# A change to a kernel

A Trainium2 kernel in raw Bass. Each change is traced through the code before it is run; then its result is given, and at the end why.

## The inputs

From the reference program:

~~~python
D_MODEL = 1024
BATCH = 1
SEQ = 512
DEPTH = 1
DEC_BATCH = 8
DEC_SEQ = 4
PAST_LEN = 4096
PAGE_SIZE = 128
D_MIX = D_MODEL
D_MLSTM = D_MIX // 2
MH = 4
DH = D_MLSTM // MH
D_S5 = D_MIX // 4
S5_CH = 16
S5_G = D_S5 // S5_CH
S5_P = 64
D_CONV = D_MIX - D_MLSTM - D_S5
CONV_W = 3
D_FF = ((8 * D_MODEL // 3 + 127) // 128) * 128
CHUNK = 64
EPS = 1e-6
SPLIT_SIZES = (D_MLSTM, D_MLSTM, D_MLSTM, D_MLSTM, MH, MH, D_S5, D_CONV, D_CONV, D_CONV)
PROJ_W = sum(SPLIT_SIZES)
kernel_name = "hymba_style_mlstm_s5_shortconv_macaron"
_drawn_inputs = setup_inputs
def setup_inputs(seed: int = 0) -> dict:
    key = jax.random.key(seed)
    ks = jax.random.split(key, 32)
    f32 = jnp.float32
    nrm = lambda k, shp, s: jax.random.normal(k, shp, f32) * s
    L = DEPTH
    a_im = jnp.broadcast_to(jnp.pi * jnp.arange(S5_P, dtype=f32), (L, S5_G, S5_P))
    fg_base = jnp.broadcast_to(jnp.linspace(3.0, 6.0, MH, dtype=f32), (L, MH))
    return {
        "x_prompt": nrm(ks[0], (BATCH, SEQ, D_MODEL), 1.0),
        "x_sample": nrm(ks[1], (DEC_BATCH, DEC_SEQ, D_MODEL), 1.0),
        "state_mlstm_C": nrm(ks[2], (L, DEC_BATCH, MH, DH, DH), 0.1),
        "state_mlstm_n": nrm(ks[3], (L, DEC_BATCH, MH, DH), 0.1),
        "state_mlstm_m": nrm(ks[4], (L, DEC_BATCH, MH), 0.5),
        "state_s5_re": nrm(ks[5], (L, DEC_BATCH, S5_G, S5_P), 0.5),
        "state_s5_im": nrm(ks[6], (L, DEC_BATCH, S5_G, S5_P), 0.5),
        "state_conv": nrm(ks[7], (L, DEC_BATCH, CONV_W - 1, D_CONV), 1.0),
        "ffn1_w1": nrm(ks[8], (L, D_MODEL, D_FF), D_MODEL ** -0.5),
        "ffn1_w3": nrm(ks[9], (L, D_MODEL, D_FF), D_MODEL ** -0.5),
        "ffn1_w2": nrm(ks[10], (L, D_FF, D_MODEL), D_FF ** -0.5),
        "ffn2_w1": nrm(ks[11], (L, D_MODEL, D_FF), D_MODEL ** -0.5),
        "ffn2_w3": nrm(ks[12], (L, D_MODEL, D_FF), D_MODEL ** -0.5),
        "ffn2_w2": nrm(ks[13], (L, D_FF, D_MODEL), D_FF ** -0.5),
        "norm_g": 1.0 + nrm(ks[14], (L, 6, D_MODEL), 0.02),
        "w_in": nrm(ks[15], (L, D_MODEL, PROJ_W), D_MODEL ** -0.5),
        "ig_bias": nrm(ks[16], (L, MH), 0.1),
        "fg_bias": fg_base + nrm(ks[17], (L, MH), 0.1),
        "s5_a_re": -0.5 + nrm(ks[18], (L, S5_G, S5_P), 0.01),
        "s5_a_im": a_im + nrm(ks[19], (L, S5_G, S5_P), 0.01),
        "s5_log_dt": jax.random.uniform(ks[20], (L, S5_G), f32, math.log(0.001), math.log(0.1)),
        "s5_b_re": nrm(ks[21], (L, S5_G, S5_P, S5_CH), (2 * S5_CH) ** -0.5),
        "s5_b_im": nrm(ks[22], (L, S5_G, S5_P, S5_CH), (2 * S5_CH) ** -0.5),
        "s5_c_re": nrm(ks[23], (L, S5_G, S5_CH, S5_P), (2 * S5_P) ** -0.5),
        "s5_c_im": nrm(ks[24], (L, S5_G, S5_CH, S5_P), (2 * S5_P) ** -0.5),
        "s5_d": nrm(ks[25], (L, D_S5), 1.0),
        "w_glu": nrm(ks[26], (L, D_S5, D_S5), D_S5 ** -0.5),
        "conv_w": nrm(ks[27], (L, CONV_W, D_CONV), CONV_W ** -0.5),
        "mix_g": 1.0 + nrm(ks[28], (L, D_MIX), 0.02),
        "w_out": nrm(ks[29], (L, D_MIX, D_MODEL), D_MIX ** -0.5),
    }
def setup_inputs(seed=0):
    import zlib
    import numpy as np
    out = dict(_drawn_inputs(seed))
    spreads = {}
    factors = {}
    for name, (base, spread) in spreads.items():
        noise = np.random.default_rng([zlib.crc32(name.encode()), seed]).standard_normal(out[name].shape)
        drawn = base * np.exp(spread * noise) if base else spread * noise
        out[name] = __import__('jax').numpy.asarray(drawn.astype(out[name].dtype))
    for name, factor in factors.items():
        out[name] = (out[name] * factor).astype(out[name].dtype)
    return out
~~~

## The kernel

This version passes the check below. Parts that the changes do not touch are left out, as marked.

~~~python
from contextlib import ExitStack
import numpy as np
import concourse.bass as bass
from concourse import mybir
F32 = mybir.dt.float32
F32R = mybir.dt.float32r
I32 = mybir.dt.int32
ALU = mybir.AluOpType
ACT = mybir.ActivationFunctionType
P = 128
D_MODEL, SEQ, DEC_BATCH, DEC_SEQ = 1024, 512, 8, 4
MH, DH, S5_G, S5_P, S5_CH, D_CONV, CONV_W = 4, 128, 16, 64, 16, 256, 3
D_FF = 2816
EPS = 1e-6
TS = DEC_BATCH * DEC_SEQ
T = SEQ + TS
HALF = T // 2
KD = D_MODEL // P
FT = D_FF // P
PARTS = (8, 8, 6)
assert sum(PARTS) == FT
UNIT = KD * P
NT = SEQ // P
NTT = NT + 1
LAST = T - P
SJ = S5_G * S5_P // P
CH = SEQ // 2
WBLK = [sum(SEQ - P * i for i in range(j)) for j in range(NT + 1)]
WCOL = WBLK[NT] + P
BIG = 3.0e38
MAGIC = 12582912.0
M_GATE, M_U, M_Q, M_K, M_V, M_CG, M_HC, M_BG, M_O, M_END = 0, 1, 3, 7, 11, 15, 17, 19, 21, 25
FFN_UNITS = 2 * FT + KD * len(PARTS)
MIX_BASE = FFN_UNITS
OUT_BASE = MIX_BASE + M_END
FFN2_BASE = OUT_BASE + KD
PRM = {}
# ... lines 38 to 43 left out
NPRM = _at
CST = {}
# ... lines 46 to 49 left out
NCST = _at
NCST2 = MH * P + CH
PI_BELOW = 3.1415925
# ... lines 53 to 55 left out
def build(nc, A):
    with ExitStack() as ctx:
# ... lines 58 to 64 left out
        def sem(name):
            return ctx.enter_context(nc.semaphore(name))
        ps = ctx.enter_context(nc.psum_tensor("ps", [P, 8, 512], F32))
        psf = ps[:].rearrange("p b c -> p (b c)")
        x = sb("x", [P, KD, T])
        xh = sb("xh", [P, KD, T], F32R)
        xl = sb("xl", [P, KD, T], F32R)
# ... lines 72 to 74 left out
        act_t = sb("act_t", [P, 2, T])
# ... lines 76 to 84 left out
        stat = sb("stat", [P, 64])
# ... lines 86 to 107 left out
        V_AT = used[0]
# ... lines 109 to 132 left out
        acc = sb("acc", [P, T], at=mbc_at)
# ... lines 134 to 150 left out
        norm_g = prm_["norm_g"].rearrange("p (n k) -> p n k", n=6)
# ... lines 152 to 158 left out
        R_G, R_F, R_E, R_B, R_GM, R_M, R_KEEP, R_BND = range(8)
        R_IN = 24
# ... lines 161 to 165 left out
        def row(r, a=0, b=T):
            return rows[0:MH, r, a:b]
# ... lines 168 to 174 left out
        xh_ready = sem("xh_ready")
        xl_ready = sem("xl_ready")
# ... lines 177 to 184 left out
        ysq_used = sem("ysq_used")
        xsq_ready = sem("xsq_ready")
        xsq_used = sem("xsq_used")
        x_new = sem("x_new")
        stat_done = sem("stat_done")
        var_ready = sem("var_ready")
        std_ready = sem("std_ready")
# ... lines 192 to 200 left out
        dve_chain = sem("dve_chain")
# ... lines 202 to 249 left out
        OUTS_N = [0]
# ... lines 251 to 255 left out
            def ffn(f, u0):
                w13, w2 = A[f"w13_{f}"], A[f"w2_{f}"]
                k0 = 0
                for n in PARTS:
                    first = 1 if f == 0 and k0 == 0 else 0
                    with spe.Fori(first, n) as i:
                        for c in range(2):
                            load(u0 + 2 * i + c, (u0 + c) % 2, w13[2 * k0 + 2 * i + c])
                    u0 += 2 * n
                    with spe.Fori(0, KD // 2) as i:
                        for c in range(2):
                            load(u0 + 2 * i + c, (u0 + c) % 2, w2[2 * i + c, :, k0 * P:(k0 + n) * P], n * P)
                    u0 += KD
                    k0 += n
# ... lines 270 to 318 left out
        def _(act):
            cnt = {"norm": 0, "xs": 0, "xf": 0, "bc": 0, "e": 0, "sq": 0}
            def split(u, par, half, cols=UNIT):
                act.wait_ge(raw_full[par], 16 * (half + 1))
                act.wait_ge(unit_used, u + 1)
                nc.scalar.copy(wh[par][:, 0:cols], raw[par][:, 0:cols]).then_inc(hi_done, 1)
            def silu(hm, s):
                act.wait_ge(a_ready, hm + 1)
                nc.scalar.activation(act_t[:, s], act_t[:, s], ACT.Silu).then_inc(silu_ready, 1)
            def hidden_hi(hm, s, mi):
                act.wait_ge(h_ready, hm + 3)
                nc.scalar.copy(hh[:, mi, :], dve_t[:, s]).then_inc(h_hi, 1)
            def down_evac(m, s, yb, qb, last):
                if last:
                    act.wait_ge(y_evac, yb + m + 3)
                    act.wait_ge(ysq_used, qb + m + 1)
                    nc.scalar.activation(act_t[:, s], y[:, m, :], ACT.Square).then_inc(ysq_ready, 1)
            def angles(n):
                for _ in range(n):
                    j = cnt["e"]
                    cnt["e"] += 1
                    act.wait_ge(ang_ready, j + 1)
                    nc.scalar.activation(ei[:, j], angd[:, j], ACT.Sin, scale=2 * PI_BELOW).then_inc(e_sin, 1)
                    nc.scalar.activation(er[:, j], angd[:, j], ACT.Sin, scale=PI_BELOW).then_inc(e_sin, 1)
                    act.wait_ge(e_sin, 3 * j + 2)
                    nc.scalar.activation(er[:, j], er[:, j], ACT.Square).then_inc(e_sin, 1)
            def ffn(f, u0, hb, yb, qb, before):
                prev = before
                for p, n in enumerate(PARTS):
                    last = p == len(PARTS) - 1
                    if f == 0 and p:
                        angles(2)
                    half = lambda c: (u0 + c) // 2
                    split(u0, u0 % 2, half(0))
                    prev[0]()
                    split(u0 + 1, (u0 + 1) % 2, half(1))
                    prev[1]()
                    split(u0 + 2, u0 % 2, half(2))
                    if p == 0:
                        scales_out()
                    silu(hb, 0)
                    split(u0 + 3, (u0 + 1) % 2, half(3))
                    hidden_hi(hb, 0, 0)
                    with act.Fori(1, n // 2) as i:
                        for c in range(4):
                            split(u0 + 4 * i + c, (u0 + c) % 2, (u0 + c) // 2 + 2 * i)
                            mi, s = 2 * i - 1 + c // 2, (c // 2 + 1) % 2
                            if c % 2:
                                hidden_hi(hb + mi, s, mi)
                            else:
                                silu(hb + mi, s)
                    u1 = u0 + 2 * n
                    if f == 0 and p:
                        angles(2)
                    split(u1, u1 % 2, u1 // 2, n * P)
                    silu(hb + n - 1, 1)
                    split(u1 + 1, (u1 + 1) % 2, (u1 + 1) // 2, n * P)
                    hidden_hi(hb + n - 1, 1, n - 1)
                    if last:
                        sqrt_table()
                    with act.Fori(1, KD // 2) as i:
                        for c in range(2):
                            split(u1 + 2 * i + c, (u1 + c) % 2, (u1 + c) // 2 + i, n * P)
                            down_evac(2 * i - 2 + c, c, yb, qb, last)
                    prev = [lambda yb=yb, last=last: down_evac(6, 0, yb, qb, last),
                            lambda yb=yb, last=last: down_evac(7, 1, yb, qb, last)]
                    u0 = u1 + KD
                    hb += n
                    yb += KD
                return prev
            def sqrt_table():
                nc.scalar.activation(stat[0:1, 62:63], stat[0:1, 62:63], ACT.Sqrt)
            def root(w=NTT):
                n = cnt["norm"]
                cnt["norm"] += 1
                act.wait_ge(var_ready, n + 1)
                nc.scalar.activation(stat[:, 8:8 + w], stat[:, 0:w], ACT.Sqrt).then_inc(std_ready, 1)
# ... lines 396 to 408 left out
            def pre_norm(n_x):
                for kk in range(KD):
                    if n_x is None:
                        square(x[:, kk], lambda: act.wait_ge(x_in[kk // 2], 16))
                    else:
                        square(x[:, kk], lambda: act.wait_ge(x_new, n_x + kk + 1))
                root()
                for kk in range(KD):
                    hi_part(kk)
            def inputs(g, ready):
                for kk in range(KD):
                    ready(kk)
                    nc.scalar.activation(xh[:, kk], x[:, kk], ACT.Copy, scale=norm_g[:, g, kk:kk + 1]).then_inc(xh_ready, 1)
                    cnt["xs"] += 1
                    square(x[:, kk], lambda: None)
                root()
            def scales_out():
                cnt["bc"] += 1
                act.wait_ge(bc_done, cnt["norm"])
                nc.scalar.copy(bcs[:], psf[:, 6 * 512:6 * 512 + T]).then_inc(bc_evac, 1)
            def x_loaded(kk):
                if kk == 0:
                    act.wait_ge(gain_in, 16)
                    act.wait_ge(split_done, 2)
                    sqrt_table()
                act.wait_ge(x_in[kk // 2], 16)
            tail = ffn(0, 0, 0, 0, 0, [lambda: None, lambda: inputs(0, x_loaded)])
            def mix_split(i):
                u = MIX_BASE + i
                split(u, u % 2, u // 2)
            mix_split(0)
            tail[0]()
            mix_split(1)
            tail[1]()
            root()
            pre_norm(0)
            def evac(i, dst, func=ACT.Copy, scale=1.0):
                act.wait_ge(unit_used, MIX_BASE + i + 3)
                b = 2 * (i % 2)
                nc.scalar.activation(halves(dst), pair(b), func, scale=scale).then_inc(t_evac, 1)
            def tile(i):
                if i == M_GATE:
# ... lines 451 to 552 left out
            for h in range(MH + 1):
# ... lines 554 to 556 left out
                if h < MH:
                    square(mbc[:, h], lambda: act.wait_ge(hso_ready, h + 1))
            def out_sq(m):
                act.wait_ge(y_evac, 24 + m + 3)
                act.wait_ge(ysq_used, KD + m + 1)
                act.wait_ge(xsq_used, cnt["sq"])
                nc.scalar.activation(act_t[:, m % 2], y[:, m], ACT.Square).then_inc(ysq_ready, 1)
            for m in range(2, KD):
                u = OUT_BASE + m
                split(u, u % 2, u // 2)
                out_sq(m - 2)
            def before_ffn2():
                out_sq(7)
                root()
                inputs(4, lambda kk: act.wait_ge(x_new, KD + kk + 1))
            tail = ffn(1, FFN2_BASE, FT, 32, 2 * KD, [lambda: out_sq(6), before_ffn2])
            tail[0]()
            tail[1]()
            root()
        @block.vector
        def _(dve):
            V = nc.vector
            chain = [0]
            def link(ins):
                chain[0] += 1
                ins.then_inc(dve_chain, 1)
                dve.wait_ge(dve_chain, chain[0])
            def note(ins):
                chain[0] += 1
                ins.then_inc(dve_chain, 1)
            def settle():
                dve.wait_ge(dve_chain, chain[0])
            cnt = {"norm": 0, "xs": 0, "bc": 0}
            def lo_part(u, par, cols=UNIT):
                dve.wait_ge(hi_done, u + 1)
                V.tensor_tensor(wl[par][:, 0:cols], raw[par][:, 0:cols], wh[par][:, 0:cols].bitcast(F32),
                                ALU.subtract).then_inc(split_done, 1)
            def up_first(hm, s, u):
                dve.wait_ge(unit_used, u + 3)
                dve.wait_ge(h_ready, hm + 1)
                V.tensor_tensor(halves(act_t[:, s]), pair(4 * s), halves(bcs[:]), ALU.mult).then_inc(a_ready, 1)
            def up_second(hm, s, u, mi):
                dve.wait_ge(silu_ready, hm + 1)
                dve.wait_ge(unit_used, u + 3)
                V.tensor_tensor(halves(dve_t[:, s]), pair(4 * s + 2), halves(act_t[:, s]), ALU.mult).then_inc(h_ready, 1)
                dve.wait_ge(h_hi, hm + 1)
                V.tensor_tensor(hl[:, mi, :], dve_t[:, s], hh[:, mi, :].bitcast(F32), ALU.subtract).then_inc(h_lo, 1)
            def down_evac(m, s, yb, qb, u, p, last, banks):
                dve.wait_ge(unit_used, u + 3)
                if p == 0:
                    V.tensor_copy(halves(y[:, m, :]), pair(banks)).then_inc(y_evac, 1)
                else:
                    dve.wait_ge(y_evac, yb + m - KD + 3)
                    V.tensor_tensor(halves(y[:, m, :]), pair(banks), halves(y[:, m, :]), ALU.add).then_inc(y_evac, 1)
                if last:
                    dve.wait_ge(ysq_ready, qb + m + 1)
                    dve.wait_ge(ysq_used, qb + m + 2)
                    V.tensor_tensor(acc[:], acc[:], act_t[:, s], ALU.add).then_inc(ysq_used, 1)
            def ffn(f, u0, hb, yb, qb, before, between=lambda p, n: None):
                prev = before
                for p, n in enumerate(PARTS):
                    last = p == len(PARTS) - 1
                    lo_part(u0, u0 % 2)
                    prev[0]()
                    lo_part(u0 + 1, (u0 + 1) % 2)
                    prev[1]()
                    lo_part(u0 + 2, u0 % 2)
                    if p == 0:
                        cnt["bc"] += 1
                        dve.wait_ge(bc_evac, cnt["bc"])
                    up_first(hb, 0, u0)
                    between(p, 0)
                    lo_part(u0 + 3, (u0 + 1) % 2)
                    up_second(hb, 0, u0 + 1, 0)
                    between(p, 1)
                    with dve.Fori(1, n // 2) as i:
                        for c in range(4):
                            lo_part(u0 + 4 * i + c, (u0 + c) % 2)
                            mi, s = 2 * i - 1 + c // 2, (c // 2 + 1) % 2
                            if c % 2:
                                up_second(hb + mi, s, u0 + 2 * mi + 1, mi)
                            else:
                                up_first(hb + mi, s, u0 + 2 * mi)
                    u1 = u0 + 2 * n
                    lo_part(u1, u1 % 2, n * P)
                    up_first(hb + n - 1, 1, u1 - 2)
                    between(p, 2)
                    lo_part(u1 + 1, (u1 + 1) % 2, n * P)
                    up_second(hb + n - 1, 1, u1 - 1, n - 1)
                    between(p, 3)
                    with dve.Fori(1, KD // 2) as i:
                        for c in range(2):
                            lo_part(u1 + 2 * i + c, (u1 + c) % 2, n * P)
                            m = 2 * i - 2 + c
                            down_evac(m, c, yb, qb, u1 + m, p, last, 2 * c)
                    prev = [lambda yb=yb, p=p, last=last, u1=u1: down_evac(6, 0, yb, qb, u1 + 6, p, last, 0),
                            lambda yb=yb, p=p, last=last, u1=u1: down_evac(7, 1, yb, qb, u1 + 7, p, last, 2)]
                    u0 = u1 + KD
                    hb += n
                    yb += KD
                return prev
            def scale_col(bank, width):
                n = cnt["norm"]
                cnt["norm"] += 1
                dve.wait_ge(stat_done, n + 1)
                V.tensor_scalar(stat[:, 0:NTT], ps[:, bank, 0:NTT], 1.0 / width, EPS, ALU.mult, ALU.add).then_inc(var_ready, 1)
                dve.wait_ge(std_ready, n + 1)
                V.reciprocal(stat[:, 16:16 + NTT], stat[:, 8:8 + NTT]).then_inc(rcol_ready, 1)
                dve.wait_ge(bc_done, n + 1)
            def lo_of(kk, e):
                dve.wait_ge(xh_ready, e + 1)
                V.tensor_tensor(xl[:, kk], dve_t[:, e % 2], xh[:, kk].bitcast(F32), ALU.subtract).then_inc(xl_ready, 1)
            def scaled(tiles):
                last = None
                for kk, write in tiles:
                    e = cnt["xs"]
                    cnt["xs"] += 1
                    if e >= 2:
                        dve.wait_ge(xh_ready, e - 1)
                        dve.wait_ge(xl_ready, e - 1)
                    write(dve_t[:, e % 2])
                    if last:
                        lo_of(*last)
                    last = (kk, e)
                lo_of(*last)
            def pre_norm(g):
                scale_col(3, D_MODEL)
                bc = psf[:, 6 * 512:6 * 512 + T]
                def write(kk):
                    return lambda out: V.scalar_tensor_tensor(out, x[:, kk], norm_g[:, g, kk:kk + 1], bc, ALU.mult,
                                                              ALU.mult).then_inc(xf_ready, 1)
                scaled([(kk, write(kk)) for kk in range(KD)])
            def inputs(g, ready):
                for kk in range(KD):
                    ready(kk)
                    dve.wait_ge(xh_ready, cnt["xs"] + 1)
                    V.scalar_tensor_tensor(xl[:, kk], x[:, kk], norm_g[:, g, kk:kk + 1], xh[:, kk].bitcast(F32), ALU.mult,
                                           ALU.subtract).then_inc(xl_ready, 1)
                    cnt["xs"] += 1
                token_scale(7, D_MODEL, R_IN)
            def token_scale(bank, width, at):
                n = cnt["norm"]
                cnt["norm"] += 1
                dve.wait_ge(stat_done, n + 1)
                V.tensor_scalar(stat[:, 0:NTT], ps[:, bank, 0:NTT], 1.0 / width, EPS, ALU.mult, ALU.add).then_inc(var_ready, 1)
                dve.wait_ge(std_ready, n + 1)
                r_in = stat[:, at:at + NTT]
                V.reciprocal(r_in, stat[:, 8:8 + NTT]).then_inc(rcol_ready, 1)
                dve.wait_ge(rcol_ready, n + 1)
                link(V.scalar_tensor_tensor(stat[:, at + 8:at + 8 + NTT], r_in, 1.0 / D_MODEL, r_in, ALU.mult, ALU.mult))
            def ffn_scale(bank):
                n = cnt["norm"]
                cnt["norm"] += 1
                dve.wait_ge(stat_done, n + 1)
                link(V.tensor_tensor(stat[:, 0:NTT], ps[:, bank, 0:NTT], stat[:, R_IN + 8:R_IN + 8 + NTT], ALU.mult))
                V.tensor_scalar(stat[:, 0:NTT], stat[:, 0:NTT], 1.0, EPS, ALU.mult, ALU.add).then_inc(var_ready, 1)
                dve.wait_ge(std_ready, n + 1)
                link(V.reciprocal(stat[:, 8:8 + NTT], stat[:, 8:8 + NTT]))
                V.tensor_tensor(stat[:, 16:16 + NTT], stat[:, 8:8 + NTT], stat[:, R_IN:R_IN + NTT], ALU.mult)\
                    .then_inc(rcol_ready, 1)
                dve.wait_ge(bc_done, n + 1)
            def post_norm(g, scale):
                scale()
                bc = psf[:, 4 * 512:4 * 512 + T]
                for kk in range(KD + 1):
                    if kk < KD:
                        note(V.tensor_tensor(y[:, kk], y[:, kk], bc, ALU.mult))
                        done = chain[0]
                    if kk:
                        dve.wait_ge(dve_chain, before)
                        V.scalar_tensor_tensor(x[:, kk - 1], y[:, kk - 1], gpost[:, g, kk - 1:kk], x[:, kk - 1],
                                               ALU.mult, ALU.add).then_inc(x_new, 1)
                    before = done
            V.memset(stat[:, 62:64], 0.0).then_inc(split_done, 2)
            V.memset(stat[:, 57:58], 0.0).then_inc(unit_used, 2)
            V.memset(stat[:, 58:59], 0.0).then_inc(h_ready, 2)
            V.memset(stat[:, 59:60], 0.0).then_inc(y_evac, 2)
            V.memset(stat[:, 60:61], 0.0).then_inc(ysq_used, 2)
            note(V.memset(acc[:], 0.0))
            note(V.memset(cbd[:], 0.0))
            def par(r):
                return s5p[:, r, :]
            def exp_to(out, src):
                link(V.tensor_scalar(par(S0), src, LOG2E, MAGIC, ALU.mult, ALU.add))
                link(V.tensor_scalar(par(S0), par(S0), -MAGIC, None, ALU.add))
                link(V.tensor_scalar(par(S0), par(S0), -126.0, 127.0, ALU.max, ALU.min))
                link(V.scalar_tensor_tensor(par(S1), par(S0), -LN2_HI, src, ALU.mult, ALU.add))
                link(V.scalar_tensor_tensor(par(S1), par(S0), -LN2_LO, par(S1), ALU.mult, ALU.add))
                link(V.tensor_scalar(par(S2), par(S1), 1.0 / 5040, None, ALU.mult))
                for c in (720, 120, 24, 6, 2, 1):
                    link(V.scalar_tensor_tensor(par(S2), par(S2), 1.0 / c, par(S1), ALU.add, ALU.mult))
                link(V.tensor_scalar(par(S3).bitcast(I32), par(S0), 127.0, 8388608.0, ALU.add, ALU.mult))
                link(V.scalar_tensor_tensor(out, par(S2), 1.0, par(S3), ALU.add, ALU.mult))
            def reduce(out, src, parts):
                link(V.scalar_tensor_tensor(out, par(S0), -parts[0], src, ALU.mult, ALU.add))
                for c in parts[1:]:
                    link(V.scalar_tensor_tensor(out, par(S0), -c, out, ALU.mult, ALU.add))
            a_im = prm_["a_im"]
            def s5_scalars(p, n):
                if p:
                    return
                if n == 0:
                    dve.wait_ge(prm_in, 32)
                    settle()
                    note(V.tensor_scalar(gpost[:, 0], norm_g[:, 1], 0.5, None, ALU.mult))
                    note(V.tensor_scalar(gpost[:, 1], norm_g[:, 3], 1.0, None, ALU.mult))
                    note(V.tensor_scalar(gpost[:, 2], norm_g[:, 5], 0.5, None, ALU.mult))
                    link(V.tensor_scalar(par(LRE), prm_["a_re"], -1e-4, None, ALU.min))
                    exp_to(par(DT), prm_["log_dt"])
                elif n == 1:
                    link(V.tensor_tensor(par(THETA), a_im, par(DT), ALU.mult))
                    link(V.tensor_tensor(par(S4), par(LRE), par(DT), ALU.mult))
                    exp_to(par(MAG), par(S4))
                elif n == 2:
                    link(V.tensor_scalar(par(S0), par(THETA), INV_2PI, MAGIC, ALU.mult, ALU.add))
                    link(V.tensor_scalar(par(S0), par(S0), -MAGIC, None, ALU.add))
                    reduce(par(S4), par(THETA), (C1, C2, C3))
                    link(V.tensor_scalar(par(FF), par(S4), INV_2PI, None, ALU.mult))
                    link(V.tensor_scalar(par(S0), par(FF), 4096.0, MAGIC, ALU.mult, ALU.add))
                    link(V.tensor_scalar(par(FHI), par(S0), -MAGIC, 1.0 / 4096, ALU.add, ALU.mult))
                    link(V.tensor_copy(par(S0), par(FHI)))
                    reduce(par(S5), par(S4), (C1, C2, C3))
                    link(V.tensor_scalar(par(FLO), par(S5), INV_2PI, None, ALU.mult))
                else:
                    link(V.tensor_tensor(par(S0), par(LRE), par(LRE), ALU.mult))
                    link(V.tensor_tensor(par(S1), a_im, a_im, ALU.mult))
                    link(V.tensor_tensor(par(S0), par(S0), par(S1), ALU.add))
                    V.reciprocal(par(IDEN), par(S0)).then_inc(s5_par, 1)
            def x_loaded(kk):
                if kk == 0:
                    dve.wait_ge(gain_in, 16)
                dve.wait_ge(x_in[kk // 2], 16)
            tail = ffn(0, 0, 0, 0, 0, [lambda: None, lambda: inputs(0, x_loaded)], s5_scalars)
            lo_part(MIX_BASE, MIX_BASE % 2)
            tail[0]()
            lo_part(MIX_BASE + 1, (MIX_BASE + 1) % 2)
            tail[1]()
            post_norm(0, lambda: ffn_scale(6))
            pre_norm(2)
            def gate(s):
# ... lines 797 to 936 left out
                def write(out):
                    V.scalar_tensor_tensor(out[:, 0:SEQ], src[:, 0:SEQ], g, ps[:, bank, :], ALU.mult, ALU.mult).then_inc(dve_chain, 1)
                    chain[0] += 1
                    V.scalar_tensor_tensor(out[:, SEQ:T], src[:, SEQ:T], g, ps[:, 6, 8:8 + TS], ALU.mult, ALU.mult)\
                     .then_inc(dve_chain, 1)
                    chain[0] += 1
                    settle()
                    V.memset(stat[:, 55:56], 0.0).then_inc(xf_ready, 1)
# ... lines 945 to 1013 left out
            link(V.memset(acc[:], 0.0))
            def out_evac(m):
                dve.wait_ge(unit_used, OUT_BASE + m + 3)
                V.tensor_copy(halves(y[:, m]), pair(2 * (m % 2))).then_inc(y_evac, 1)
                dve.wait_ge(ysq_ready, KD + m + 1)
                dve.wait_ge(ysq_used, KD + m + 2)
                V.tensor_tensor(acc[:], acc[:], act_t[:, m % 2], ALU.add).then_inc(ysq_used, 1)
            for m in range(2, KD):
                u = OUT_BASE + m
                lo_part(u, u % 2)
                out_evac(m - 2)
            def before_ffn2():
                out_evac(7)
                post_norm(1, lambda: scale_col(6, D_MODEL))
                note(V.memset(acc[:], 0.0))
                inputs(4, lambda kk: None)
            tail = ffn(1, FFN2_BASE, FT, 32, 2 * KD, [lambda: out_evac(6), before_ffn2])
            tail[0]()
            tail[1]()
            post_norm(2, lambda: ffn_scale(6))
        @block.gpsimd
        def _(pool):
            G = nc.gpsimd
            chain = [0]
            def link(ins):
                chain[0] += 1
                ins.then_inc(pool_chain, 1)
                pool.wait_ge(pool_chain, chain[0])
            def note(ins):
                chain[0] += 1
                ins.then_inc(pool_chain, 1)
            def settle():
                pool.wait_ge(pool_chain, chain[0])
            def signal(s_):
                settle()
                G.memset(stat[:, 61:62], 0.0).then_inc(s_, 1)
            def par(r):
                return s5p[:, r, :]
            def madd(out, src, a, b):
                return G.tensor_scalar(out, src, a, b, ALU.mult, ALU.add)
            pool.wait_ge(prm_in, 32)
            pool.wait_ge(s5_par, 1)
            tp = tpos
            for j in range(SJ):
# ... lines 1058 to 1069 left out
            for j in range(SJ):
                pool.wait_ge(e_sin, 3 * j + 3)
                note(madd(er[:, j], er[:, j], -2.0, 1.0))
            settle()
# ... lines 1074 to 1102 left out
                note(madd(cbd[a, 2, :, c], c_re[a], 1.0, 0.0))
                note(madd(cbd[a, 3, :, c], c_im[a], -1.0, 0.0))
            signal(f_ready)
            pool.wait_ge(x_new, KD)
            note(G.memset(row(R_KEEP), 1.0))
            note(G.memset(row(R_BND), BIG))
            settle()
            G.memset(starts(row(R_KEEP)), 0.0).then_inc(masks_ready, 2)
            G.memset(starts(row(R_BND)), -BIG).then_inc(masks_ready, 2)
            pool.wait_ge(bus_evac, 4)
            big = lambda r, n: par(r).unsqueeze(2).to_broadcast([P, SJ, n])
            note(G.tensor_tensor(tmp5[:, 0], bus[:, 0], big(FRE, TS), ALU.mult))
# ... lines 1115 to 1164 left out
            for h in range(MH):
                pool.wait_ge(w_exp, 2 * h + 2)
                for jb in range(NT):
                    w = wgt[:, h, WBLK[jb]:WBLK[jb] + P]
# ... lines 1169 to 1172 left out
            for h in range(MH):
                pool.wait_ge(nat_evac, 2 * MH + 2)
                if h >= 2:
                    pool.wait_ge(st_done, h - 1)
                for a in range(NT):
                    note(madd(vw[:, h % 2, a, 0:P], vn[:, h, a], cols[:, 16 + 4 * a + h:17 + 4 * a + h], 0.0))
                note(madd(vw[:, h % 2, :, P], cols[:, 16 + h:32:MH], 1.0, 0.0))
                if h:
                    pool.wait_ge(cps_done, 2 * h)
                note(G.tensor_tensor(vbig[0:TS], sn[0:TS, 1, h].unsqueeze(1).to_broadcast([TS, DEC_BATCH, P]),
                                     wkm[0:TS, h].unsqueeze(2).to_broadcast([TS, DEC_BATCH, P]), ALU.mult))
                signal(vw_ready)
                pool.wait_ge(inter_done, h + 1)
                note(G.tensor_tensor(cs[:, h], cs[:, h],
                                     sbc[:, h, DEC_SEQ - 1::DEC_SEQ].unsqueeze(2).to_broadcast([P, DEC_BATCH, P]), ALU.mult))
                signal(cdec_ready)
        @block.tensor
        def _(pe):
            mm = nc.tensor.matmul
            cnt = {"norm": 0, "sq": 0, "post": 0, "bc": 0}
            def unit(par, bank, n, a_hi, a_lo, wait_k=None, after_k=None):
                for kk in range(n):
                    if wait_k:
                        wait_k(kk)
                    for i, (w, a) in enumerate(((wh, a_hi), (wh, a_lo), (wl, a_hi))):
                        for s in range(2):
                            last = mm(ps[:, bank + s, 0:HALF], w[par][:, kk * P:(kk + 1) * P],
                                      a[:, kk, s * HALF:(s + 1) * HALF], start=(kk == 0 and i == 0),
                                      stop=(kk == n - 1 and i == 2))
                    if after_k and kk < n - 1:
                        after_k(kk)
                last.then_inc(unit_used, 1)
                if after_k:
                    after_k(n - 1)
            def ffn(u0, hb, yb, e0):
                def up(u, h, c, wait_k=None, after_k=None):
                    pe.wait_ge(split_done, u + c + 3)
                    if c % 2 == 0:
                        pe.wait_ge(h_ready, h + c // 2 + 1)
                    unit((u0 + c) % 2, 2 * c, KD, xh, xl, wait_k, after_k)
                for p, n in enumerate(PARTS):
                    if p == 0:
                        up(u0, hb, 0, lambda kk: pe.wait_ge(xl_ready, e0 + kk + 1), lambda kk: squares(kk, KD, 7))
                        up(u0, hb, 1)
                        spread(R_IN, 6, 7, 0)
                        up(u0, hb, 2)
                        cnt["bc"] += 1
                        pe.wait_ge(bc_evac, cnt["bc"])
                        up(u0, hb, 3)
                    with pe.Fori(1 if p == 0 else 0, n // 2) as i:
                        for c in range(4):
                            if c < 2 and p:
                                pe.wait_ge(y_evac, yb + 1 + c)
                            up(u0 + 4 * i, hb + 2 * i, c)
                    u0 += 2 * n
                    with pe.Fori(0, KD // 2) as i:
                        for c in range(2):
                            pe.wait_ge(split_done, u0 + 2 * i + c + 3)
                            pe.wait_ge(y_evac, yb + 2 * i + c + 1)
                            unit((u0 + c) % 2, 2 * c, n, hh, hl,
                                 (lambda kk: pe.wait_ge(h_lo, hb + kk + 1)) if c == 0 else None)
                    u0 += KD
                    hb += n
                    yb += KD
            def token_sums(src, bank, first, last):
                for c in range(NTT):
                    lo = P * c if c < NT else LAST
                    ins = mm(ps[:, bank, c:c + 1], src[:, lo:lo + P], ones, start=(first and c == 0), stop=last,
                             skip_group_check=True)
                return ins
            def squares(i, n, bank):
                pe.wait_ge(xsq_ready, cnt["sq"] + 1)
                token_sums(act_t[:, cnt["sq"] % 2], bank, i == 0, i == n - 1).then_inc(xsq_used, 1)
                cnt["sq"] += 1
                if i == n - 1:
                    mm(ps[:, bank, NTT:NTT + 1], ident, ones, start=False, stop=True, skip_group_check=True)\
                        .then_inc(stat_done, 1)
            def spread(col, bank, bank_s, col_s):
                n = cnt["norm"]
                cnt["norm"] += 1
                pe.wait_ge(rcol_ready, n + 1)
                for c in range(NTT):
                    w = P if c < NT else TS
                    out = ps[:, bank, P * c:P * c + P] if c < NT else ps[:, bank_s, col_s:col_s + TS]
                    ins = mm(out, stat[:, col + c:col + 1 + c].to_broadcast([P, P]), ident[:, P - w:P], start=True, stop=True)
                ins.then_inc(bc_done, 1)
            def pre_norm():
                for kk in range(KD):
                    squares(kk, KD, 3)
                spread(16, 6, 7, 0)
            def post_norm():
                cnt["post"] += KD
                pe.wait_ge(ysq_used, cnt["post"] + 2)
                token_sums(acc, 6, True, True).then_inc(stat_done, 1)
                spread(16, 4, 5, 0)
            pe.wait_ge(cst_in, 16)
# ... lines 1269 to 1440 left out
_OUTS = {
# ... lines 1442 to 1464 left out
    xs = np.concatenate([np.asarray(i["x_prompt"])[0], np.asarray(i["x_sample"]).reshape(TS, D_MODEL)])
# ... lines 1466 to 1508 left out
def kernel(**inputs):
# ... lines 1510 to 1513 left out
    A = {n: nc.dram_tensor(n, a.shape, F32, kind="ExternalInput").ap() for n, a in arrays.items()}
    for n, shape in _OUTS.items():
        A[n] = nc.dram_tensor(n, shape, F32, kind="ExternalOutput").ap()
# ... lines 1517 to 1532 left out
~~~

## The check

Each version is built for the chip and then run in the instruction-level simulator with its race detector on. The run must end, and the outputs must be finite and agree with the reference within bounds. A version can fail by a data race, a semaphore race, a deadlock, NaN or inf, wrong values, a read of memory that it has not written, or a refusal by the build. The simulator fills memory that was never written with NaN and refuses most reads of bytes that still belong to an earlier tile. The race detector takes semaphore waits and drains, with what follows from them, as order. Queue order serves between TensorE's matmuls and transposes, except in the row-tile case below; on another engine it does not order a compute instruction's write after an earlier compute instruction's read, whatever the distance. It also counts as data races, when nothing orders them, two engines on one PSUM bank and 32-partition quadrant, reads included; two matmuls from different row tiles of one tiling mode into one bank and quadrant; and two Pool instructions in which different Q7 cores both read or both write the same 16 partitions, the cores being counted from each operand's start partition. A wait on an engine's compute instruction covers its earlier compute instructions. Most reads of SBUF or PSUM bytes last written under another tensor's name are refused, padding included.

## Change 1, to the kernel above

~~~diff
--- before.py
+++ after.py
@@ -185,6 +185,7 @@
         ysq_used = sem("ysq_used")
         xsq_ready = sem("xsq_ready")
         xsq_used = sem("xsq_used")
+        xacc_ready = sem("xacc_ready")
         x_new = sem("x_new")
         stat_done = sem("stat_done")
         var_ready = sem("var_ready")
@@ -342,22 +343,28 @@
                     nc.scalar.activation(er[:, j], angd[:, j], ACT.Sin, scale=PI_BELOW).then_inc(e_sin, 1)
                     act.wait_ge(e_sin, 3 * j + 2)
                     nc.scalar.activation(er[:, j], er[:, j], ACT.Square).then_inc(e_sin, 1)
-            def ffn(f, u0, hb, yb, qb, before):
+            def ffn(f, u0, hb, yb, qb, before, inputs):
                 prev = before
                 for p, n in enumerate(PARTS):
                     last = p == len(PARTS) - 1
-                    if f == 0 and p:
-                        angles(2)
                     half = lambda c: (u0 + c) // 2
                     split(u0, u0 % 2, half(0))
                     prev[0]()
-                    split(u0 + 1, (u0 + 1) % 2, half(1))
-                    prev[1]()
+                    if p:
+                        split(u0 + 1, (u0 + 1) % 2, half(1))
+                        prev[1]()
+                    else:
+                        prev[1]()
+                        split(u0 + 1, (u0 + 1) % 2, half(1))
+                        inputs()
                     split(u0 + 2, u0 % 2, half(2))
-                    if p == 0:
+                    if p:
+                        silu(hb, 0)
+                        split(u0 + 3, (u0 + 1) % 2, half(3))
+                    else:
+                        split(u0 + 3, (u0 + 1) % 2, half(3))
                         scales_out()
-                    silu(hb, 0)
-                    split(u0 + 3, (u0 + 1) % 2, half(3))
+                        silu(hb, 0)
                     hidden_hi(hb, 0, 0)
                     with act.Fori(1, n // 2) as i:
                         for c in range(4):
@@ -369,7 +376,7 @@
                                 silu(hb + mi, s)
                     u1 = u0 + 2 * n
                     if f == 0 and p:
-                        angles(2)
+                        angles(4)
                     split(u1, u1 % 2, u1 // 2, n * P)
                     silu(hb + n - 1, 1)
                     split(u1 + 1, (u1 + 1) % 2, (u1 + 1) // 2, n * P)
@@ -432,14 +439,15 @@
                     act.wait_ge(split_done, 2)
                     sqrt_table()
                 act.wait_ge(x_in[kk // 2], 16)
-            tail = ffn(0, 0, 0, 0, 0, [lambda: None, lambda: inputs(0, x_loaded)])
+            nothing = lambda: None
+            tail = ffn(0, 0, 0, 0, 0, [nothing, nothing], lambda: inputs(0, x_loaded))
             def mix_split(i):
                 u = MIX_BASE + i
                 split(u, u % 2, u // 2)
             mix_split(0)
             tail[0]()
+            tail[1]()
             mix_split(1)
-            tail[1]()
             root()
             pre_norm(0)
             def evac(i, dst, func=ACT.Copy, scale=1.0):
@@ -565,11 +573,10 @@
                 u = OUT_BASE + m
                 split(u, u % 2, u // 2)
                 out_sq(m - 2)
-            def before_ffn2():
-                out_sq(7)
+            def ffn2_inputs():
                 root()
                 inputs(4, lambda kk: act.wait_ge(x_new, KD + kk + 1))
-            tail = ffn(1, FFN2_BASE, FT, 32, 2 * KD, [lambda: out_sq(6), before_ffn2])
+            tail = ffn(1, FFN2_BASE, FT, 32, 2 * KD, [lambda: out_sq(6), lambda: out_sq(7)], ffn2_inputs)
             tail[0]()
             tail[1]()
             root()
@@ -612,23 +619,30 @@
                     dve.wait_ge(ysq_ready, qb + m + 1)
                     dve.wait_ge(ysq_used, qb + m + 2)
                     V.tensor_tensor(acc[:], acc[:], act_t[:, s], ALU.add).then_inc(ysq_used, 1)
-            def ffn(f, u0, hb, yb, qb, before, between=lambda p, n: None):
+            def ffn(f, u0, hb, yb, qb, before, inputs, between=lambda p, n: None):
                 prev = before
                 for p, n in enumerate(PARTS):
                     last = p == len(PARTS) - 1
                     lo_part(u0, u0 % 2)
                     prev[0]()
-                    lo_part(u0 + 1, (u0 + 1) % 2)
-                    prev[1]()
+                    if p:
+                        lo_part(u0 + 1, (u0 + 1) % 2)
+                        prev[1]()
+                    else:
+                        prev[1]()
+                        lo_part(u0 + 1, (u0 + 1) % 2)
+                        inputs()
                     lo_part(u0 + 2, u0 % 2)
-                    if p == 0:
+                    if p:
+                        up_first(hb, 0, u0)
+                        lo_part(u0 + 3, (u0 + 1) % 2)
+                    else:
+                        lo_part(u0 + 3, (u0 + 1) % 2)
                         cnt["bc"] += 1
                         dve.wait_ge(bc_evac, cnt["bc"])
-                    up_first(hb, 0, u0)
+                        up_first(hb, 0, u0)
+                    up_second(hb, 0, u0 + 1, 0)
                     between(p, 0)
-                    lo_part(u0 + 3, (u0 + 1) % 2)
-                    up_second(hb, 0, u0 + 1, 0)
-                    between(p, 1)
                     with dve.Fori(1, n // 2) as i:
                         for c in range(4):
                             lo_part(u0 + 4 * i + c, (u0 + c) % 2)
@@ -640,10 +654,10 @@
                     u1 = u0 + 2 * n
                     lo_part(u1, u1 % 2, n * P)
                     up_first(hb + n - 1, 1, u1 - 2)
-                    between(p, 2)
+                    between(p, 1)
                     lo_part(u1 + 1, (u1 + 1) % 2, n * P)
                     up_second(hb + n - 1, 1, u1 - 1, n - 1)
-                    between(p, 3)
+                    between(p, 2)
                     with dve.Fori(1, KD // 2) as i:
                         for c in range(2):
                             lo_part(u1 + 2 * i + c, (u1 + c) % 2, n * P)
@@ -686,14 +700,11 @@
                     return lambda out: V.scalar_tensor_tensor(out, x[:, kk], norm_g[:, g, kk:kk + 1], bc, ALU.mult,
                                                               ALU.mult).then_inc(xf_ready, 1)
                 scaled([(kk, write(kk)) for kk in range(KD)])
-            def inputs(g, ready):
-                for kk in range(KD):
-                    ready(kk)
-                    dve.wait_ge(xh_ready, cnt["xs"] + 1)
-                    V.scalar_tensor_tensor(xl[:, kk], x[:, kk], norm_g[:, g, kk:kk + 1], xh[:, kk].bitcast(F32), ALU.mult,
-                                           ALU.subtract).then_inc(xl_ready, 1)
-                    cnt["xs"] += 1
-                token_scale(7, D_MODEL, R_IN)
+            def input_lo(g, kk):
+                dve.wait_ge(xh_ready, cnt["xs"] + 1)
+                V.scalar_tensor_tensor(xl[:, kk], x[:, kk], norm_g[:, g, kk:kk + 1], xh[:, kk].bitcast(F32), ALU.mult,
+                                       ALU.subtract).then_inc(xl_ready, 1)
+                cnt["xs"] += 1
             def token_scale(bank, width, at):
                 n = cnt["norm"]
                 cnt["norm"] += 1
@@ -704,6 +715,7 @@
                 V.reciprocal(r_in, stat[:, 8:8 + NTT]).then_inc(rcol_ready, 1)
                 dve.wait_ge(rcol_ready, n + 1)
                 link(V.scalar_tensor_tensor(stat[:, at + 8:at + 8 + NTT], r_in, 1.0 / D_MODEL, r_in, ALU.mult, ALU.mult))
+                link(V.memset(acc[:], 0.0))
             def ffn_scale(bank):
                 n = cnt["norm"]
                 cnt["norm"] += 1
@@ -715,7 +727,7 @@
                 V.tensor_tensor(stat[:, 16:16 + NTT], stat[:, 8:8 + NTT], stat[:, R_IN:R_IN + NTT], ALU.mult)\
                     .then_inc(rcol_ready, 1)
                 dve.wait_ge(bc_done, n + 1)
-            def post_norm(g, scale):
+            def post_norm(g, scale, after_x=lambda kk: None):
                 scale()
                 bc = psf[:, 4 * 512:4 * 512 + T]
                 for kk in range(KD + 1):
@@ -726,13 +738,15 @@
                         dve.wait_ge(dve_chain, before)
                         V.scalar_tensor_tensor(x[:, kk - 1], y[:, kk - 1], gpost[:, g, kk - 1:kk], x[:, kk - 1],
                                                ALU.mult, ALU.add).then_inc(x_new, 1)
+                    if kk > 1:
+                        after_x(kk - 2)
                     before = done
+                after_x(KD - 1)
             V.memset(stat[:, 62:64], 0.0).then_inc(split_done, 2)
             V.memset(stat[:, 57:58], 0.0).then_inc(unit_used, 2)
             V.memset(stat[:, 58:59], 0.0).then_inc(h_ready, 2)
             V.memset(stat[:, 59:60], 0.0).then_inc(y_evac, 2)
             V.memset(stat[:, 60:61], 0.0).then_inc(ysq_used, 2)
-            note(V.memset(acc[:], 0.0))
             note(V.memset(cbd[:], 0.0))
             def par(r):
                 return s5p[:, r, :]
@@ -753,9 +767,7 @@
                     link(V.scalar_tensor_tensor(out, par(S0), -c, out, ALU.mult, ALU.add))
             a_im = prm_["a_im"]
             def s5_scalars(p, n):
-                if p:
-                    return
-                if n == 0:
+                if p == 0 and n == 0:
                     dve.wait_ge(prm_in, 32)
                     settle()
                     note(V.tensor_scalar(gpost[:, 0], norm_g[:, 1], 0.5, None, ALU.mult))
@@ -763,11 +775,11 @@
                     note(V.tensor_scalar(gpost[:, 2], norm_g[:, 5], 0.5, None, ALU.mult))
                     link(V.tensor_scalar(par(LRE), prm_["a_re"], -1e-4, None, ALU.min))
                     exp_to(par(DT), prm_["log_dt"])
-                elif n == 1:
+                elif p == 0 and n == 1:
                     link(V.tensor_tensor(par(THETA), a_im, par(DT), ALU.mult))
                     link(V.tensor_tensor(par(S4), par(LRE), par(DT), ALU.mult))
                     exp_to(par(MAG), par(S4))
-                elif n == 2:
+                elif p == 0 and n == 2:
                     link(V.tensor_scalar(par(S0), par(THETA), INV_2PI, MAGIC, ALU.mult, ALU.add))
                     link(V.tensor_scalar(par(S0), par(S0), -MAGIC, None, ALU.add))
                     reduce(par(S4), par(THETA), (C1, C2, C3))
@@ -777,7 +789,7 @@
                     link(V.tensor_copy(par(S0), par(FHI)))
                     reduce(par(S5), par(S4), (C1, C2, C3))
                     link(V.tensor_scalar(par(FLO), par(S5), INV_2PI, None, ALU.mult))
-                else:
+                elif p == 1 and n == 0:
                     link(V.tensor_tensor(par(S0), par(LRE), par(LRE), ALU.mult))
                     link(V.tensor_tensor(par(S1), a_im, a_im, ALU.mult))
                     link(V.tensor_tensor(par(S0), par(S0), par(S1), ALU.add))
@@ -786,11 +798,17 @@
                 if kk == 0:
                     dve.wait_ge(gain_in, 16)
                 dve.wait_ge(x_in[kk // 2], 16)
-            tail = ffn(0, 0, 0, 0, 0, [lambda: None, lambda: inputs(0, x_loaded)], s5_scalars)
+            def ffn1_inputs():
+                for kk in range(KD):
+                    x_loaded(kk)
+                    input_lo(0, kk)
+                token_scale(7, D_MODEL, R_IN)
+            nothing = lambda: None
+            tail = ffn(0, 0, 0, 0, 0, [nothing, nothing], ffn1_inputs, s5_scalars)
             lo_part(MIX_BASE, MIX_BASE % 2)
             tail[0]()
+            tail[1]()
             lo_part(MIX_BASE + 1, (MIX_BASE + 1) % 2)
-            tail[1]()
             post_norm(0, lambda: ffn_scale(6))
             pre_norm(2)
             def gate(s):
@@ -1022,12 +1040,10 @@
                 u = OUT_BASE + m
                 lo_part(u, u % 2)
                 out_evac(m - 2)
-            def before_ffn2():
-                out_evac(7)
-                post_norm(1, lambda: scale_col(6, D_MODEL))
-                note(V.memset(acc[:], 0.0))
-                inputs(4, lambda kk: None)
-            tail = ffn(1, FFN2_BASE, FT, 32, 2 * KD, [lambda: out_evac(6), before_ffn2])
+            def ffn2_inputs():
+                post_norm(1, lambda: scale_col(6, D_MODEL), lambda kk: input_lo(4, kk))
+                token_scale(7, D_MODEL, R_IN)
+            tail = ffn(1, FFN2_BASE, FT, 32, 2 * KD, [lambda: out_evac(6), lambda: out_evac(7)], ffn2_inputs)
             tail[0]()
             tail[1]()
             post_norm(2, lambda: ffn_scale(6))
@@ -1051,6 +1067,18 @@
                 return s5p[:, r, :]
             def madd(out, src, a, b):
                 return G.tensor_scalar(out, src, a, b, ALU.mult, ALU.add)
+            def sum_squares():
+                n = sum_squares.tiles
+                pool.wait_ge(xsq_ready, n + 2)
+                G.tensor_tensor(acc[:], act_t[:, n % 2], act_t[:, (n + 1) % 2], ALU.add).then_inc(xsq_used, 2)
+                for kk in range(2, KD):
+                    pool.wait_ge(xsq_ready, n + kk + 1)
+                    pool.wait_ge(xsq_used, n + kk)
+                    G.tensor_tensor(acc[:], acc[:], act_t[:, (n + kk) % 2], ALU.add).then_inc(xsq_used, 1)
+                pool.wait_ge(xsq_used, n + KD)
+                G.memset(stat[:, 61:62], 0.0).then_inc(xacc_ready, 1)
+            sum_squares.tiles = 0
+            sum_squares()
             pool.wait_ge(prm_in, 32)
             pool.wait_ge(s5_par, 1)
             tp = tpos
@@ -1103,6 +1131,8 @@
                 note(madd(cbd[a, 2, :, c], c_re[a], 1.0, 0.0))
                 note(madd(cbd[a, 3, :, c], c_im[a], -1.0, 0.0))
             signal(f_ready)
+            sum_squares.tiles = KD
+            sum_squares()
             pool.wait_ge(x_new, KD)
             note(G.memset(row(R_KEEP), 1.0))
             note(G.memset(row(R_BND), BIG))
@@ -1186,11 +1216,13 @@
                 note(G.tensor_tensor(cs[:, h], cs[:, h],
                                      sbc[:, h, DEC_SEQ - 1::DEC_SEQ].unsqueeze(2).to_broadcast([P, DEC_BATCH, P]), ALU.mult))
                 signal(cdec_ready)
+            sum_squares.tiles = 2 * KD + 4 + MH
+            sum_squares()
         @block.tensor
         def _(pe):
             mm = nc.tensor.matmul
-            cnt = {"norm": 0, "sq": 0, "post": 0, "bc": 0}
-            def unit(par, bank, n, a_hi, a_lo, wait_k=None, after_k=None):
+            cnt = {"norm": 0, "sq": 0, "post": 0, "bc": 0, "acc": 0}
+            def unit(par, bank, n, a_hi, a_lo, wait_k=None):
                 for kk in range(n):
                     if wait_k:
                         wait_k(kk)
@@ -1199,23 +1231,20 @@
                             last = mm(ps[:, bank + s, 0:HALF], w[par][:, kk * P:(kk + 1) * P],
                                       a[:, kk, s * HALF:(s + 1) * HALF], start=(kk == 0 and i == 0),
                                       stop=(kk == n - 1 and i == 2))
-                    if after_k and kk < n - 1:
-                        after_k(kk)
                 last.then_inc(unit_used, 1)
-                if after_k:
-                    after_k(n - 1)
             def ffn(u0, hb, yb, e0):
-                def up(u, h, c, wait_k=None, after_k=None):
+                def up(u, h, c, wait_k=None):
                     pe.wait_ge(split_done, u + c + 3)
                     if c % 2 == 0:
                         pe.wait_ge(h_ready, h + c // 2 + 1)
-                    unit((u0 + c) % 2, 2 * c, KD, xh, xl, wait_k, after_k)
+                    unit((u0 + c) % 2, 2 * c, KD, xh, xl, wait_k)
                 for p, n in enumerate(PARTS):
                     if p == 0:
-                        up(u0, hb, 0, lambda kk: pe.wait_ge(xl_ready, e0 + kk + 1), lambda kk: squares(kk, KD, 7))
+                        up(u0, hb, 0, lambda kk: pe.wait_ge(xl_ready, e0 + kk + 1))
                         up(u0, hb, 1)
+                        input_sums(7)
+                        up(u0, hb, 2)
                         spread(R_IN, 6, 7, 0)
-                        up(u0, hb, 2)
                         cnt["bc"] += 1
                         pe.wait_ge(bc_evac, cnt["bc"])
                         up(u0, hb, 3)
@@ -1256,9 +1285,13 @@
                     out = ps[:, bank, P * c:P * c + P] if c < NT else ps[:, bank_s, col_s:col_s + TS]
                     ins = mm(out, stat[:, col + c:col + 1 + c].to_broadcast([P, P]), ident[:, P - w:P], start=True, stop=True)
                 ins.then_inc(bc_done, 1)
+            def input_sums(bank):
+                cnt["acc"] += 1
+                pe.wait_ge(xacc_ready, cnt["acc"])
+                token_sums(acc, bank, True, True).then_inc(stat_done, 1)
+                cnt["sq"] += KD
             def pre_norm():
-                for kk in range(KD):
-                    squares(kk, KD, 3)
+                input_sums(3)
                 spread(16, 6, 7, 0)
             def post_norm():
                 cnt["post"] += KD
~~~

### Trace

1. Hunks in order.
   - New semaphore `xacc_ready`.
   - ACT `ffn`: at p=0 the order is `prev[0]`, `prev[1]`, `split(u0+1)`, `inputs()`, `split(u0+2)`, `split(u0+3)`, `scales_out`, `silu`. `angles(2)` twice becomes `angles(4)` once.
   - ACT tail: `tail[1]` precedes `mix_split(1)`. `before_ffn2` is divided.
   - DVE `ffn`: same reorder; `between` renumbered 0..2.
   - DVE `inputs` becomes `input_lo`, called through `after_x` inside `post_norm(1)`.
   - `token_scale` ends with a memset of `acc`; the initial memset and the one before ffn2 go.
   - `s5_scalars`: the IDEN part moves to p=1, n=0.
   - Pool: `sum_squares` three times (tiles 0, 8, 24) over `act_t`, `acc`, `xsq_used`, `stat[:,61]`.
   - PE: `after_k` goes; `input_sums(7)` after up 1, `spread` after up 2, `input_sums(3)` in `pre_norm`.

2. Counts of `xsq_used`. The first Pool add consumes two tiles and increments by 2; kk=2..7 add six more, giving n+8. The self waits are n+2 for kk=2, n+5 for kk=5, n+7 for kk=7, each equal to what earlier adds supplied, so the read-modify-write of `acc` is ordered. `square` is left out; its reuse wait cannot be read. With the two slots `act_t[:, n % 2]`, tile n+1 needs only tile n-1 free, so a two-slot wait is met before Pool needs `xsq_ready` n+2.

3. Can different engines meet an `xsq_used` wait? Increments 1..16 are Pool's and 17..24 are PE's. PE passes `pe.wait_ge(xacc_ready, 2)` before its own, and that memset follows `pool.wait_ge(xsq_used, 16)`. The third Pool sum waits `xsq_ready` 26, made after ACT's `act.wait_ge(xsq_used, cnt["sq"])` at 24 in `out_sq`. The increments are ordered both ways. The 24 is 8+8+4+4; the mixer's four extra squares stand in omitted lines.

4. `acc` in ffn1. Pool's first write has no earlier accessor now that the initial memset is gone. PE reads after `xacc_ready` 1. DVE's `link(V.memset(acc[:], 0.0))` comes after `dve.wait_ge(stat_done, n + 1)`, attached to the last `token_sums` matmul. The adds of the last part then start on zero, as DVE linked the memset.

5. `acc` for the mixer norm. Pool writes again after `xsq_ready` 10. ACT's squares there wait `x_new`, which DVE gives after `ffn_scale` waited for the `stat_done` of PE's read. There is no write over a live sum. The add writes all T columns without reading the old `acc`. `acc` shares `mbc_at`; the retained `link(V.memset(acc[:], 0.0))` before `out_evac` renews the name after `mbc`. Other users of those bytes are in left-out lines.

6. `acc` for ffn2. DVE's adds end at `ysq_used`, PE reads in `post_norm`, then `scale_col(6)` waits `stat_done`, `x_new` follows, then squares, then Pool. The next memset, in `token_scale`, waits for the following `stat_done`. Closed in both directions.

7. `act_t`. Does DVE's `up_first` into `act_t[:,0]` meet a Pool read? `inputs()` on DVE passed `stat_done`, which needed `xacc_ready`, which needed all Pool adds. Closed.

8. The Pool memset of `stat[:, 61:62]` repeats the byte that `signal` uses. Before it comes `pool.wait_ge(xsq_used, n + KD)`, a completion of a later Pool instruction, which covers the preceding `signal` memset. After it, `settle()` in the next `signal` waits on later chained instructions. All operands start at partition 0, so each Q7 core keeps its own 16 partitions. Operands are fp32 SBUF, none PSUM, which the Trainium skill's GPSIMD engine page requires.

9. Deadlock at p=0, ffn1 (u0=0). ACT: split 0 and 1, squares, root. DVE: lo 0 (`split_done` 3), lo 1 (4), inputs. PE: up 0 waits 3, up 1 waits 4, then `input_sums(7)`, giving `stat_done`. DVE gives `var_ready`, ACT root, DVE `rcol_ready`, lo 2 (5). ACT split 2 waits `unit_used` 3, met by unit 0. PE up 2 waits 5, then `spread`. ACT split 3 waits `unit_used` 4, met by unit 1. `scales_out` waits `bc_done`, then `bc_evac`. PE up 3 waits `split_done` 6 from lo 3, which stands before DVE's `bc_evac` wait. The chain advances.

10. Deadlock at ffn2. ACT: split(u0), `out_sq(6)`, `out_sq(7)`, then split(u0+1), which waits for unit u0-1. `out_evac(7)` already needs that unit. DVE gives lo(u0+1), then `post_norm(1)`. PE's `post_norm` precedes up 0. `out_sq(7)` waits `ysq_used` 16, supplied by add 5 of `out_evac` with the initial 2 plus 8. The ffn1 tail is alike: `mix_split(1)` needs the last down unit, which `tail[1]` needed too.

11. Interleaved `input_lo(kk)`. DVE reads `x[:, kk]` after its own write; the order comes from `xh_ready`, since ACT waited `x_new` KD+kk+1. At loop kk=2 it handles tile 0; at kk=8 tile 6; after the loop tile 7. ACT may stall in square 2 until the first add of Pool's third sum, which waits `xsq_ready` 26, already raised by squares 0 and 1, and otherwise needs nothing of DVE beyond the head loop. No cycle.

12. PSUM. Up c uses banks 2c and 2c+1. In ffn2 up 2 writes 4 and 5 while `post_norm` reads the spread in 4 and 5? The last `xl_ready` comes after DVE's last `bc` read, and up 0 waited for it. `input_sums(7)` writes bank 7, read by `token_scale` before `rcol_ready`; `spread` into 6 and 7 waits `rcol_ready`. Up 2 writes only 4 and 5. In `input_sums(3)`, bank 3 was last read by the down evacuation of m=7, ordered by `ysq_used` to PE's `post_norm`.

13. Accumulation bits. `token_sums(acc, bank, True, True)` sets start only at c==0; later columns find clear bits and overwrite. The Trainium skill's PSUM page gives that per-bank clear. The dropped `ident` matmul wrote column NTT, outside the `0:NTT` that DVE reads.

14. S5 work. `s5_par` is now raised at p=1, n=0, before DVE's Fori. ACT's `angles(4)` follows its own Fori in p=1, so DVE has passed it; Pool needs only `prm_in` and `s5_par` to go on. Two calls give 8 = SJ. `between` values (0,0),(0,1),(0,2),(1,0) run all four parts in order. Pool's work before `sum_squares` number 2 needs `e_sin` 24, given at p=2, before the mixer norm. Waits in Pool's omitted lines before `f_ready` cannot be read.

15. Weighing. No printed line yields a race, a cycle or a wrong sum; adding the squares in fp32 before one matmul changes rounding only. The riskiest new access is Pool's `acc` write against DVE's memset and PE's read, closed by `xacc_ready`, `stat_done` and `x_new`. What remains is the left-out `square` and the tensors overlapping `mbc_at`. The forecast is a pass.

Verdict before the run: it passes the check (chance of passing: 84 in 100).

### Result

The version passed the check.

## Why change 1 passed

A near version failed with a data race:

~~~text
RaceCondition: Single-core race (core 0)
WRITE(acc_95) without proper synchronization with prior op WRITE(acc_95) which is DVE instruction #6, but this WRITE is only synchronized with DVE instructions through #2.
Prior Instruction I-1842 : DVE Memset out=[dt.float32@acc_95_set:[[544, 128], [1, 544]]] mode=Const constant=0  update:S[dve_chain]++1
Current Instruction I-3779 :  PL TensorTensor out=[dt.float32@acc_95_set:[[544, 128], [1, 544]]] in=[dt.float32@act_t_58_set:[[1088, 128], [1, 544]], dt.float32@act_t_58_set+544:[[1088, 128], [1, 544]]] op=AluOpType.add  update:S[xsq_used]+=2
~~~

From that version to this one:

~~~diff
--- before.py
+++ after.py
@@ -716,5 +716,5 @@
                 dve.wait_ge(rcol_ready, n + 1)
                 link(V.scalar_tensor_tensor(stat[:, at + 8:at + 8 + NTT], r_in, 1.0 / D_MODEL, r_in, ALU.mult, ALU.mult))
-                note(V.memset(acc[:], 0.0))
+                link(V.memset(acc[:], 0.0))
             def ffn_scale(bank):
                 n = cnt["norm"]
@@ -748,5 +748,4 @@
             V.memset(stat[:, 59:60], 0.0).then_inc(y_evac, 2)
             V.memset(stat[:, 60:61], 0.0).then_inc(ysq_used, 2)
-            note(V.memset(acc[:], 0.0))
             note(V.memset(cbd[:], 0.0))
             def par(r):
~~~

The fragile place is the start of ffn1, where Pool becomes the first writer of `acc`: `G.tensor_tensor(acc[:], act_t[:, n % 2], act_t[:, (n + 1) % 2], ALU.add)`. It waits only for `xsq_ready`, which ACT raises.

In the near version the setup still held `note(V.memset(acc[:], 0.0))`. After five memsets that carry other semaphores it is DVE instruction #6, as the message says, and it raises only `dve_chain`. Pool does not wait on that. What Pool inherits through ACT reaches DVE #2, likely through the `unit_used` wait in `split`. Two writes of `acc` on two engines were therefore unordered.

This version deletes the setup memset, so nothing precedes Pool's first write. That add writes all of `acc` without reading it. The zero for the down-projection sums now comes from `link(V.memset(acc[:], 0.0))` in `token_scale`, after `dve.wait_ge(stat_done, n + 1)`. That wait covers PE's read, which itself waited for Pool's `xacc_ready`.

In the kernel before the change the setup memset was safe: only DVE wrote `acc` there, its `settle()` in `s5_scalars` waited on `dve_chain` before its adds, and PE read it after `ysq_used`.

The deciding rule, from the check's statement and the message, is that writes on two engines need a semaphore path; a mere distance in time is none.

The trace in hindsight. The forecast was right. Step 4 decided it: Pool's first write "has no earlier accessor now that the initial memset is gone", and the DVE memset follows `stat_done`. The initial memset and Pool's first write are exactly the pair the near version's message names.

Recounts hold: Pool's waits n+2 to n+7 and the final n+8, `xsq_ready` 26 for tiles 24, `ysq_used` 16 as 2 + 8 + 6 adds, and `e_sin` 24.

Steps 2, 5, 14 and 15 rested partly on left-out lines (`square`, other users of the `mbc_at` bytes, Pool's waits before `f_ready`), as did step 3 for the mixer's four extra squares and step 10 for where PE calls `post_norm`. The pass settles those doubts for the simulator only; a chip was not run.

To carry over. When a buffer's first writer moves to another engine, look for the old setup memset of that buffer: it must be removed or ordered before the new writer by a semaphore that the new writer's waits reach.
